# A change to a kernel

A Trainium2 kernel in raw Bass. Each change is traced through the code before it is run; then its result is given, and at the end why.

## The inputs

From the reference program:

~~~python
D_MODEL = 1024
BATCH = 1
SEQ = 512
DEPTH = 1
MEM_LEN = 256
HEAD_DIM = 64
N_DIFF_HEADS = 4
DIFF_V_DIM = 2 * HEAD_DIM
N_FOX_HEADS = 8
N_MEM_HEADS = 4
MEM_HEAD_DIM = D_MODEL // N_MEM_HEADS
D_FF = 4 * D_MODEL
N_BUCKETS = 32
MAX_DISTANCE = 128
Q_BLOCK = 128
EPS = 1e-6
DIFF_QK_W = N_DIFF_HEADS * 2 * HEAD_DIM
DIFF_V_W = N_DIFF_HEADS * DIFF_V_DIM
FOX_W = N_FOX_HEADS * HEAD_DIM
IN_SPLITS = [DIFF_QK_W, DIFF_QK_W, DIFF_V_W, FOX_W, FOX_W, FOX_W, N_FOX_HEADS, D_MODEL, D_MODEL]
IN_COLS = int(sum(IN_SPLITS))
IN_OFFSETS = [int(v) for v in np.cumsum(IN_SPLITS)[:-1]]
DEPTH_2 = 2
N_EVEN = (DEPTH_2 + 1) // 2
N_ODD = DEPTH_2 // 2
XA_HEADS = 4
XA_HEAD_DIM = D_MODEL // XA_HEADS
POOL_W = D_MODEL // 2
POOL_WINDOWS = (2, 4, 8, 16)
N_POOL_GROUPS = len(POOL_WINDOWS)
POOL_GROUP = POOL_W // N_POOL_GROUPS
CONV_W = D_MODEL // 2
CONV_K = 31
MLA_HEADS = 16
QK_NOPE = 64
QK_ROPE = 32
V_HEAD = 64
Q_LORA = 384
KV_LORA = 256
ROPE_THETA = 10000.0
D_FF_2 = 2816
def setup_inputs(seed=0):
    out = dict(first_inputs(seed))
    for name, value in second_inputs(seed + 1).items():
        if name != "x":
            out[name + "_2"] = value
    return out
def setup_inputs(seed=0):
    import zlib
    import numpy as np
    out = dict(_drawn_inputs(seed))
    spreads = {}
    factors = {'lambda_k1': 3.832,
     'lambda_q2': 4.063,
     'g_subln': 5.878,
     'g_mix': 3.012,
     'g_mem_q': 8.0,
     'g_mem_kv': 8.0,
     'g_mlp': 3.087,
     'norm_mix_g_2': 6.795,
     'norm_xa_g_2': 8.0,
     'norm_mem_g_2': 8.0,
     'norm_ffn_g_2': 5.169,
     'ffn_conv_b_2': 8.0,
     'pool_scale_2': 8.0,
     'conv_dw_b_2': 8.0,
     'conv_ln_g_2': 8.0,
     'conv_ln_b_2': 34.835,
     'mla_q_norm_g_2': 8.0,
     'mla_kv_norm_g_2': 8.0,
     'final_norm_g_2': 8.422}
    for name, (base, spread) in spreads.items():
        noise = np.random.default_rng([zlib.crc32(name.encode()), seed]).standard_normal(out[name].shape)
        drawn = base * np.exp(spread * noise) if base else spread * noise
        out[name] = __import__('jax').numpy.asarray(drawn.astype(out[name].dtype))
    for name, factor in factors.items():
        out[name] = (out[name] * factor).astype(out[name].dtype)
    return out
~~~

## The kernel

This version passes the check below. Parts that the changes do not touch are left out, as marked.

~~~python
from contextlib import ExitStack
import numpy as np
import concourse.bass as bass
from concourse import mybir
ALU = mybir.AluOpType
ACT = mybir.ActivationFunctionType
F32 = mybir.dt.float32
FR = mybir.dt.float32r
BF16 = mybir.dt.bfloat16
I32 = mybir.dt.int32
AX_X = mybir.AxisListType.X
P = 128
T = 512
TT = T // P
D = 1024
KD = D // P
MEM = 256
MT = MEM // P
# ... lines 19 to 23 left out
XA_HEADS = 4
# ... lines 25 to 32 left out
def constants():
    keep = np.zeros((P, P + 66), np.float32)
# ... lines 35 to 48 left out
class Ring:
    def __init__(self):
        self.who = []
        self.base = {}
    def add(self, name, who):
        self.base[name] = len(self.who)
        self.who += list(who)
    def done(self, g):
# ... lines 57 to 65 left out
def attention_events(name, heads, lag, extra):
    ev = []
    n = heads * TT
    pending = []
    for step in range(n + lag):
# ... lines 71 to 75 left out
        if pending and pending[0][0] <= step:
            h = pending.pop(0)[1]
            ev.append(("V", h, 0))
            if "M" in extra:
                ev.append(("M", h, 0))
        if step >= lag:
# ... lines 82 to 88 stand in the diff
            ev.append(("M", h, 0))
    return ev
class Plan:
    def __init__(self):
        self.L = Ring()
        self.S = Ring()
        self.blocks = []
        self.block_end = []
        self.block_base = {}
        self.events = {}
    def weights(self, name, src, nk, cols, places, groups_each):
        self.block_base[name] = len(self.blocks)
# ... lines 101 to 103 left out
def make_plan():
    p = Plan()
    L, S = p.L, p.S
# ... lines 107 to 110 left out
    def feat(name, src, who, cols, row=0, nk=8, width=256, chunk=P):
        per = width // chunk
        L.add(name, who * (per * len(cols)))
        p.weights(name, src, nk, width, [(row, c) for c in cols], per)
# ... lines 115 to 144 left out
        p.events[name] = (ev, at)
    attention("diff", DIFF_HEADS, 3, "v", 2, extra="M")
    def gates(tag, col, out):
        for half in (0, 1):
# ... lines 149 to 171 left out
    def mlp(name, nf, up, up_who, down, second=None):
        L.base[name] = len(L.who)
        p.block_base[name] = len(p.blocks)
# ... lines 175 to 202 left out
    mlp("ffn0", FF2 // 256, [("ffn_w_up_2:0", FF2, "a"), ("ffn_w_up_2:0", 0, "v")], None, "ffn_w_down_2:0")
    a_norm()
    feat("dq", "mla_w_dq_dkv_2", "v", [0, 256])
    L.add("dq2", "vv")
    p.weights("dq2", "mla_w_dq_dkv_2", 8, 160, [(0, 512)], 2)
# ... lines 208 to 214 stand in the diff
        attention(f"mla{half}", 8, 3, "a", 1)
    feat("mla_o", "mla_w_o_2", "v", [0, 256, 512, 768])
    cross(2, "xa_wq_2:1", "xa_wkv_2:1", "xa_wo_2:1")
    a_norm()
    mlp("ffn1", FF2 // 256, [("ffn_w_up_2:1", FF2, "a"), ("ffn_w_up_2:1", 0, "v")], None, "ffn_w_down_2:1")
# ... lines 220 to 224 left out
ROUND = 12582912.0
TWO_PI = (6.28125, 2029 * 2.0 ** -20, 2 * np.pi - 6.28125 - 2029 * 2.0 ** -20)
PI32 = 3.1415925
TAPS = 4 * CONV_K
U = {"diff": 0, "fox": 16, "xa0": 48, "xa1": 64, "mla0": 80, "mla1": 112, "xa2": 144}
# ... lines 230 to 248 left out
def build(nc, A, out):
    plan = make_plan()
    L, S = plan.L, plan.S
    COL, NCOL = vector_columns()
# ... lines 253 to 265 left out
    def weight(name):
        name, _, layer = name.partition(":")
        a = A[name]
        return a[int(layer or 0)] if len(a.shape) == 3 else a
    with ExitStack() as ctx:
# ... lines 271 to 279 left out
        keep = sb("keep", [P, P + 66])
# ... lines 281 to 297 left out
        arena = sb("arena", [P, 22016])
        def ar(off, *shape):
            n = int(np.prod(shape))
            assert off + n <= 22016
            v = arena[:, off:off + n]
            if len(shape) == 2:
# ... lines 304 to 314 stand in the diff
        bias8, nck = ar(R0 + 12288, 4, T), ar(R0 + 14336, 2, T)
        merged, sg = ar(R0, 8, T), ar(R0 + 4096, 4, T)
        x_st = ar(R0, TT, D)
        once = ar(R0 + 4096, 768)
        v_st = ar(R0 + 4864, 4, P)
        rel = arena[0:32, R0 + 5376:R0 + 5380]
        lams = ar(R0 + 5400, 4, 64)
        rrow = arena[0:4, R0 + 5700:R0 + 6340]
        bias_up = ar(4096, 4, T)
        fz, fm, fe, flg, fone, fmin = (arena[0:8, o:o + T] for o in (0, 512, 1024, 1536, 2048, 2560))
        cum = sb("cum", [8, T])[:, :]
# ... lines 326 to 334 stand in the diff
        GW, UW = T + CONV_K - 1, T + 16
        gl, up_ = ar(R0, 4, GW), ar(R0 + 2168, 4, UW)
        cvt, sgb = ar(R0 + 4280, 4, T), ar(R0 + 6328, 2, T)
        pw_a, pw_b = ar(R0 + 7352, UW), ar(R0 + 7880, UW)
        pooled = ar(R0 + 8408, 4, T)
        pool_wt = ar(R0 + 10456, 4, P)
        ptmp = ar(R0 + 10968, 16)
# ... lines 342 to 351 stand in the diff
        ps_l = [ctx.enter_context(nc.psum_tensor(f"ps_l{i}", [P, T], F32)) for i in range(4)]
        ps_s = [ctx.enter_context(nc.psum_tensor(f"ps_s{i}", [P, T], F32)) for i in range(4)]
        ld_keep, ld_once, ld_vec, ld_x, ld_small = (sem(s) for s in ("ld_keep", "ld_once", "ld_vec", "ld_x", "ld_small"))
        ld_bias, ld_mem, ld_pw, ld_pos, st_out = (sem(s) for s in ("ld_bias", "ld_mem", "ld_pw", "ld_pos", "st_out"))
        w_loaded = [sem("w_loaded0"), sem("w_loaded1")]
        w_hi_made, w_lo_made = sem("w_hi_made"), sem("w_lo_made")
        l_full, s_full = sem("l_full"), sem("s_full")
        l_free = {"v": sem("l_free_v"), "a": sem("l_free_a")}
# ... lines 360 to 365 left out
        forget_m, forget_l, cum_ready = sem("forget_m"), sem("forget_l"), sem("cum_ready")
# ... lines 367 to 372 left out
        ang_r, sincos, c_sq, c_acc, c_rs, c_h, c_hi, c_lo = (
            sem(s) for s in ("ang_r", "sincos", "c_sq", "c_acc", "c_rs", "c_h", "c_hi", "c_lo"))
        rope_k, rope_q, kpe_put = sem("rope_k"), sem("rope_q"), sem("kpe_put")
        n_vec_dmas = sum((COL[v] + n // P - 1) // P - COL[v] // P + 1 for v, n in VECTORS)
        def wait_group(e, ring, g, i=None, dg=0):
            e.wait_ge(l_full if ring is L else s_full, lin(lambda r: g + 1 + r * dg, i))
        def wait_read(e, ring, g, i=None, dg=0):
            free = l_free if ring is L else s_free
            who = ring.who[g if i is None else g + dg * (i if isinstance(i, int) else 1)]
            e.wait_ge(free[who], lin(lambda r: ring.done(g + r * dg)[1], i))
# ... lines 383 to 385 left out
        def bank(ring, g):
            return (ps_l if ring is L else ps_s)[g % 4]
# ... lines 388 to 399 left out
        def _(sp):
# ... lines 401 to 412 left out
            for name, size in VECTORS:
                v = flat(name).rearrange("(r p) -> r p", p=P)
                r, n = COL[name], size // P
                done = 0
# ... lines 417 to 421 left out
            def load_block(b):
                src, nk, c, r0, c0 = plan.blocks[b]
                if b >= 2:
                    sp.wait_ge(w_hi_made, b - 1)
                    sp.wait_ge(w_lo_made, b - 1)
                w = weight(src)[r0:r0 + nk * P, c0:c0 + c].rearrange("(k p) c -> p k c", p=P)
                sp.dma_start(wview(w_raw, b % 2, nk, c), w).then_inc(w_loaded[b % 2], 16)
            def load_mem(c):
                m = A["mem"] if c == 0 else A["mem_2"]
                sp.dma_start(mem_st, m[0].rearrange("(t p) d -> p t d", p=P)).then_inc(ld_mem, 16)
            load_block(0)
            load_block(1)
            sp.wait_ge(setup_v, 3)
            wait_read(sp, S, S.base["table"])
            sp.dma_start(scratch, rrow).then_inc(ld_bias, 16)
            sp.wait_ge(ld_bias, 16)
# ... lines 438 to 440 left out
            BB = plan.block_base
            def load_range(b0, b1):
                for b in range(max(2, b0), b1):
                    load_block(b)
            load_range(0, BB["proj_b0"])
            wait_group(sp, L, plan.events["fox"][1]["V", FOX_HEADS - 1, 0])
            load_mem(0)
# ... lines 448 to 461 stand in the diff
            for j in range(8):
                wait_read(sp, L, L.base["out"] + j)
                sp.dma_start(out[0].rearrange("(t p) d -> p t d", p=P)[:, :, j * P:(j + 1) * P],
                             o_st[:, :, j * P:(j + 1) * P]).then_inc(st_out, 16)
            sp.wait_ge(st_out, 16 * 8)
        @block.gpsimd
        def _(pool):
# ... lines 469 to 477 left out
        def _(pe):
# ... lines 479 to 508 left out
            def tok(b, g, nk, c, xs, tiles):
                wait_block(b)
                h, l = wview(w_hi, b % 2, nk, c), wview(w_lo, b % 2, nk, c)
                for t in range(tiles):
                    claim(pe, L, g + t)
                    for k in range(nk):
                        xh, xl = xs(k)
                        q = slice(t * P, (t + 1) * P)
                        ins = mm3(bank(L, g + t)[:, 0:c], h[:, k, :], l[:, k, :], xh[:, q], xl[:, q],
                                  k == 0, k == nk - 1, swap=True)
                    ins.then_inc(l_full, 1)
            def xa(k):
# ... lines 521 to 559 left out
            stage("qk_a", xa, ready=h_ready(0))
            g = S.base["flip"]
            pe.wait_ge(ld_bias, 16 * 5)
            for h in range(DIFF_HEADS):
                claim(pe, S, g + h)
# ... lines 565 to 573 stand in the diff
            for k in range(KD):
# ... lines 575 to 580 stand in the diff
            for t in range(TT):
                ins = pe.transpose(bank(S, g)[:, 8 * t:8 * t + 8], cum[:, t * P:(t + 1) * P], ident[0:8, 0:8])
            ins.then_inc(s_full, 1)
            def attention(name, score, values, before=None, turned=None, subln=None, keys=None):
                ev, at = plan.events[name]
# ... lines 586 to 597 left out
            def causal_turn(ubase, buf):
                def turned(g, h, i):
                    claim(pe, L, g)
                    u = TT * h + i
                    pe.wait_ge(u_p, ubase + u + 1)
                    for k in range(i + 1):
                        ins = turn(bank(L, g)[:, k * P:(k + 1) * P], buf(h, i)[:, k * P:(k + 1) * P])
                    ins.then_inc(l_full, 1)
                return turned
            def causal_values(name, rows, vt):
                at = plan.events[name][1]
                def values(g, h):
# ... lines 610 to 617 stand in the diff
            def diff_score(g, h, i):
                if h == 0 and i == 0:
                    wait_read(pe, L, L.base["v_ab"] + 15)
                n = P * (i + 1)
                for s in (0, 1):
                    claim(pe, S, g + s)
                    r = slice(64 * s, 64 * s + 64)
                    pe.matmul(bank(S, g + s)[:, 0:n], qa[r, h, i * P:(i + 1) * P], ka[r, h, 0:n],
                              start=True, stop=True).then_inc(s_full, 1)
            def diff_subln(g, h):
                claim(pe, S, g)
                pe.wait_ge(sub_sq, h + 1)
# ... lines 630 to 636 stand in the diff
                    if half == 0:
                        wait_first()
# ... lines 639 to 655 left out
            attention("fox", fox_score,
                      causal_values("fox", lambda h: slice(64 * (h % 2), 64 * (h % 2) + 64),
                                    lambda h, k: vb[:, k, h * 64:(h + 1) * 64]),
                      turned=causal_turn(U["fox"], lambda h, i: s_buf[:, i, :]), keys=fox_keys)
            gates("b", lambda: wait_read(pe, L, plan.events["fox"][1]["V", FOX_HEADS - 1, 0]))
            stage("w_o", xa, ready=lambda k: pe.wait_ge(m_lo, k + 1))
# ... lines 662 to 674 left out
            def cross(c, k_norm):
# ... lines 676 to 690 left out
                def turned(g, h, i):
                    claim(pe, L, g)
                    u = TT * h + i
                    pe.wait_ge(u_p, U[f"xa{c}"] + u + 1)
# ... lines 695 to 697 left out
                def values(g, h):
                    wait_read(pe, L, at["T", h, TT - 1])
                    for d in (0, 1):
# ... lines 701 to 707 stand in the diff
                    wait_read(pe, L, at["V", k // 2, 0] + k % 2)
                stage(f"xo{c}", xa, ready=o_ready)
            def mlp(name, nf, n_up, k_norm, lo_base):
                b0, g0 = plan.block_base[name], L.base[name]
# ... lines 712 to 776 left out
            for half in (0, 1):
                for j in (0, 1):
                    feat(plan.block_base[f"uq{half}{j}"], L.base[f"uq{half}{j}"], 3, 384, xa,
                         (lambda k: pe.wait_ge(c_lo, k + 1)), chunks=[(96 * q, 96) for q in range(4)])
                b, g = plan.block_base[f"uk{half}"], L.base[f"uk{half}"]
                wait_block(b)
                pe.wait_ge(c_lo, 5)
# ... lines 784 to 799 left out
                        ins = mm3(o, vh_, vl_, xh[:, q], xl[:, q], k == 0, k == 1, swap=True)
                    ins.then_inc(l_full, 1)
# ... lines 802 to 809 stand in the diff
                attention(f"mla{half}", score,
                          causal_values(f"mla{half}", lambda h: slice(64 * (h % 2), 64 * (h % 2) + 64),
                                        lambda h, k: vh[:, k, h * 64:(h + 1) * 64]),
                          turned=causal_turn(U[f"mla{half}"], lambda h, i: s_buf[:, i, :]))
            def mo_ready(k):
                half, h = (0, 2 * k + 1) if k < 4 else (1, 2 * (k - 4) + 1)
                wait_read(pe, L, plan.events[f"mla{half}"][1]["V", h, 0])
# ... lines 817 to 828 left out
        def _(act):
# ... lines 830 to 837 left out
            def step(ins):
                steps[0] += 1
                ins.then_inc(a_step, 1)
            def sync():
                act.wait_ge(a_step, steps[0])
# ... lines 843 to 883 left out
            def norm_rstd(k):
# ... lines 885 to 887 left out
                act.activation(rst, bank(S, g)[:, :], ACT.Ln, bias=eps_col).then_inc(s_free["a"], 1)
                wait_read(act, S, g)
                act.activation(rst, rst, ACT.Exp, scale=-0.5).then_inc(n_rstd, 1)
            def norm_hi(k, between=()):
                for n in range(KD):
                    act.wait_ge(n_h, 8 * k + n + 1)
                    act.activation(A_hi[:, n, :], h32[:, n % 2, :], ACT.Copy).then_inc(n_hi, 1)
# ... lines 895 to 899 left out
            norm_hi(0)
            act.wait_ge(setup_v, 9)
# ... lines 902 to 916 stand in the diff
                    u = plan.events[name][1]
                    if h >= 2:
                        act.wait_ge(l_full, u["V", h - 2, 0] + (2 if name[0] == "x" else 1))
# ... lines 920 to 928 stand in the diff
                g = at[kind, h, i]
                if kind == "S":
                    n = P * (i + 1)
# ... lines 932 to 938 stand in the diff
                    tc(g, h, i)
                if kind == "V":
# ... lines 941 to 944 left out
                if kind == "M":
                    wait_group(act, S, g)
                    act.activation(nck[:, h % 2, :], bank(S, g)[:, :], ACT.Ln, bias=eps_col).then_inc(s_free["a"], 1)
                    wait_read(act, S, g)
                    act.activation(nck[:, h % 2, :], nck[:, h % 2, :], ACT.Exp, scale=-0.5).then_inc(sub_rs, 1)
                    wait_read(act, L, at["V", h, 0])
                    act.activation(B_hi[:, h, :], bias8[:, h, :], ACT.Copy).then_inc(o_hi, 1)
            def mem_rstd(c):
                act.wait_ge(ld_mem, 16 * (c + 1))
                for t in range(MT):
                    act.activation(mem_junk, mem_st[:, t, :], ACT.Square, accum_out=mem_s[:, t:t + 1])\
                        .then_inc(mem_ss, 1)
                    act.wait_ge(mem_ss, (MT + 1) * c + t + 1)
                act.activation(mem_s[:, 2:4], mem_s[:, 0:2], ACT.Ln, bias=eps_col, scale=1.0 / D).then_inc(mem_ss, 1)
                act.wait_ge(mem_ss, (MT + 1) * (c + 1))
                act.activation(mem_s[:, 4:6], mem_s[:, 2:4], ACT.Exp, scale=-0.5).then_inc(mem_rs, 1)
# ... lines 961 to 974 left out
            for kind, h, i in ev:
# ... lines 976 to 984 left out
                if kind == "V":
# ... lines 986 to 989 left out
                    act.activation(B_hi[r, h // 2, :], bank(L, g)[r, :], ACT.Copy).then_inc(o_hi, 1)
# ... lines 991 to 994 left out
            for n in range(KD):
                act.wait_ge(m_ready, n + 1)
                act.activation(A_hi[:, n, :], merged[:, n, :], ACT.Copy).then_inc(m_hi, 1)
# ... lines 998 to 1008 left out
            def cross(c, k_norm, after):
                if c != 1:
                    mem_keys(c)
                norm_rstd(k_norm)
                norm_hi(k_norm, [mem_values(c, v) for v in range(2 if c == 1 else 0, 4)])
# ... lines 1014 to 1022 stand in the diff
                    if kind == "S":
                        u = TT * h + i
                        act.wait_ge(u_nm, NM[f"xa{c}"] + u + 1)
# ... lines 1026 to 1031 left out
                    if kind == "V":
                        for d in (0, 1):
                            wait_group(act, L, g + d)
                            act.activation(A_hi[:, 2 * h + d, :], bank(L, g + d)[:, :], ACT.Copy).then_inc(o_hi, 1)
                hi_and_squares(f"xo{c}", 4, after)
            def mlp_up(f, b, g, ub, hb, i=None):
                for c in (0, 1):
                    wait_group(act, L, g + c, i, 20)
                    act.activation(r32[:, c, :], bank(L, g + c)[:, :], ACT.Relu).then_inc(l_free["a"], 1)
                hi(b + 2, i, 4)
                for c in (0, 1):
                    act.wait_ge(up_f, lin(lambda r: ub + 2 * f + c + 1 + 4 * r, i))
                    act.activation(B_hi[:, 2 * (f % 2) + c, :], f32[:, c, :], ACT.Copy).then_inc(up_hi, 1)
# ... lines 1045 to 1047 left out
            def mlp(k_norm, after):
# ... lines 1049 to 1139 left out
            for q in range(4):
                act.wait_ge(ln_y, q + 1)
                act.activation(ly[:, q, :], cvt[:, q, :], ACT.Silu,
                               bias=cols[:, COL["conv_ln_b_2"] + q:COL["conv_ln_b_2"] + q + 1]).then_inc(ln_s, 1)
            for q in range(4):
                act.wait_ge(ln_s, q + 1)
                act.activation(A_hi[:, q, :], ly[:, q, :], ACT.Copy).then_inc(yb_hi, 1)
# ... lines 1147 to 1152 left out
            act.wait_ge(ang_r, 1)
            act.activation(sinT[64:96, :], sinT[64:96, :], ACT.Sin).then_inc(sincos, 1)
            act.wait_ge(ang_r, 2)
            act.activation(cosT[64:96, :], cosT[64:96, :], ACT.Sin).then_inc(sincos, 1)
            just_hi("dq", 2)
            hi(plan.block_base["dq2"] + 2)
            for n in range(5):
                wait_read(act, L, L.base["dq"] + n)
# ... lines 1161 to 1164 left out
            for j in (0, 1):
                wait_group(act, S, g + j)
                act.activation(crst[:, j, :], bank(S, g + j)[:, :], ACT.Ln, bias=eps_col).then_inc(s_free["a"], 1)
                wait_read(act, S, g + j)
                act.activation(crst[:, j, :], crst[:, j, :], ACT.Exp, scale=-0.5).then_inc(c_rs, 1)
# ... lines 1170 to 1185 stand in the diff
                    act.activation(kh[0:64, q, :], bank(L, g + q)[0:64, :], ACT.Copy).then_inc(l_free["a"], 1)
                for t in range(TT):
                    wait_group(act, L, g + 8 + t)
                    act.activation(vh[:, t, :], bank(L, g + 8 + t)[:, :], ACT.Copy).then_inc(l_free["a"], 1)
                hi(plan.block_base[f"uk{half}"] + 2)
# ... lines 1191 to 1193 left out
                for kind, h, i in ev:
# ... lines 1195 to 1205 left out
                    if kind == "V":
                        r = slice(64 * (h % 2), 64 * (h % 2) + 64)
                        wait_group(act, L, g)
                        dst = A_hi if half else B_hi
                        act.activation(dst[r, h // 2, :], bank(L, g)[r, :], ACT.Copy).then_inc(o_hi, 1)
# ... lines 1211 to 1222 left out
        def _(dve):
            steps = [0]
            def step(ins):
                steps[0] += 1
                ins.then_inc(v_step, 1)
                return steps[0]
            def sync():
                dve.wait_ge(v_step, steps[0])
# ... lines 1231 to 1316 left out
            dve.tensor_scalar(fmin, fz, 0.0, None, ALU.min).then_inc(forget_m, 1)
            dve.tensor_scalar(fone, fz, -1.0, None, ALU.mult).then_inc(forget_m, 1)
            dve.wait_ge(forget_m, 2)
            dve.tensor_tensor(fm, fz, fone, ALU.min).then_inc(forget_m, 1)
            dve.wait_ge(forget_m, 3)
            step(dve.memset(fone, 1.0))
            dve.wait_ge(forget_l, 2)
            step(dve.tensor_tensor(fmin, fmin, flg, ALU.subtract))
            sync()
            dve.tensor_tensor_scan(cum, fone, fmin, 0.0, ALU.mult, ALU.add).then_inc(cum_ready, 1)
            g = S.base["cum"]
            wait_group(dve, S, g)
            dve.tensor_scalar(ck8, bank(S, g)[:, 0:TT * 8], 8.0, None, ALU.mult).then_inc(s_free["v"], 1)
            dve.tensor_scalar(cum, cum, -8.0, None, ALU.mult).then_inc(cum_ready, 1)
            ev, at = plan.events["diff"]
            def combine(h, i):
                n = P * (i + 1)
                u = 2 * (TT * h + i)
                dve.wait_ge(u_exp, u + 2)
                a, b = u % 8, u % 8 + 1
# ... lines 1337 to 1343 stand in the diff
                                         op1=ALU.add).then_inc(u_p, 1)
            for kind, h, i in ev:
                g = at[kind, h, i]
                n = P * (i + 1)
                if kind == "S":
                    for s in (0, 1):
                        u = 2 * (TT * h + i) + s
# ... lines 1351 to 1357 stand in the diff
                        u = 2 * (TT * h + i) + s
                        wait_read(dve, S, g + s)
                        dve.tensor_scalar(nm[:, u % 8:u % 8 + 1], mx[:, u % 8:u % 8 + 1], -0.125, None, ALU.mult)\
# ... lines 1361 to 1365 left out
                if kind == "M":
# ... lines 1367 to 1369 left out
                    dve.scalar_tensor_tensor(out=bias8[:, h, :], in0=bank(L, gv)[:, :], scalar=g08,
                                             in1=nck[:, h % 2, :], op0=ALU.mult, op1=ALU.mult)\
                        .then_inc(l_free["v"], 1)
# ... lines 1373 to 1376 left out
            def gates(tag, half):
                g = L.base[f"proj_{tag}{half}"]
                for j in range(4):
# ... lines 1380 to 1382 left out
                    dst = merged[:, n, :] if tag == "a" else s_buf[:, j, :]
# ... lines 1384 to 1430 left out
            def half_values(name, hi_t, lo_t):
                def values(g, h):
# ... lines 1433 to 1435 left out
                    dve.tensor_tensor(lo_t[r, h // 2, :], bank(L, g)[r, :], hi_t[r, h // 2, :].bitcast(F32),
                                      ALU.subtract).then_inc(l_free["v"], 1)
                return values
            walk("fox", FOX_HEADS, fox_scores, lambda h, i: dve.wait_ge(u_exp, 32 + TT * h + i + 1),
# ... lines 1440 to 1447 left out
            gates("b", 1)
            for n in range(KD):
# ... lines 1450 to 1461 stand in the diff
                    wait_group(dve, L, g + n // 2)
                    dve.wait_ge(mem_hi, 8 * c + 2 * (n // 2) + 2)
                    o = slice(MEM * (n % 2), MEM * (n % 2) + MEM)
                    ins = dve.scalar_tensor_tensor(
# ... lines 1466 to 1468 left out
                    if n % 2:
                        ins.then_inc(l_free["v"], 1)
                        if c == 1:
                            taps(4)
            def cross(c, k_norm, after):
# ... lines 1474 to 1485 left out
                def values(g, h):
                    for d in (0, 1):
                        wait_group(dve, L, g + d)
                        dve.wait_ge(o_hi, OH[name] + 2 * h + d + 1)
# ... lines 1490 to 1496 stand in the diff
                b = L.base["mlp"]
                nf, ub = FF1 // 256, UPB["mlp"]
                def up(f, g, i=None):
                    for c in (0, 1):
# ... lines 1501 to 1503 left out
                        dve.tensor_tensor(f32[:, c, :], r32[:, c, :], r32[:, c, :], ALU.mult).then_inc(up_f, 1)
# ... lines 1505 to 1546 left out
            def taps(count):
                for k in range(tap_n[0], min(tap_n[0] + count, TAPS)):
# ... lines 1549 to 1553 left out
                    else:
                        dve.wait_ge(tap, k - 1)
                        ins = dve.scalar_tensor_tensor(out=cvt[:, q, :], in0=gl[:, q, j:j + T], scalar=w,
# ... lines 1557 to 1559 left out
            for q, w in enumerate(WINDOWS):
                wait_read(dve, L, L.base["pool_u"] + q)
                src, st, d = up_[:, q, :], 0, 1
                for n in range(q + 1):
                    st += d
                    dst = (pw_a, pw_b)[n % 2]
                    step(dve.tensor_tensor(dst[:, st:UW], src[:, st:UW], src[:, st - d:UW - d], ALU.add))
                    sync()
                    src, d = dst, 2 * d
# ... lines 1569 to 1611 left out
            def ffn(name, layer, k_norm, after):
# ... lines 1613 to 1619 left out
                def up(f, g, i=None):
# ... lines 1621 to 1632 left out
                    for c in (0, 1):
# ... lines 1634 to 1638 left out
                        dve.tensor_tensor(f32[:, c, :], bank(L, g + 2 + c)[:, :], sl[:, c, :], ALU.mult)\
                            .then_inc(l_free["v"], 1)
# ... lines 1641 to 1646 left out
                def down(g, i=None):
                    for n in range(KD):
                        wait_group(dve, L, g + n, i, 24)
                        dve.tensor_tensor(x[:, n, :], bank(L, g + n)[:, :], x[:, n, :], ALU.add)\
                            .then_inc(l_free["v"], 1)
# ... lines 1652 to 1661 left out
                        down(g + 4, i)
                rep(dve, (nf - 1) // 2, body)
# ... lines 1664 to 1718 stand in the diff
                gcol = col("mla_q_norm_g_2", n) if j == 0 else col("mla_kv_norm_g_2", n - 3)
                dve.scalar_tensor_tensor(out=cc[:, n, :], in0=cc[:, n, :], scalar=gcol, in1=crst[:, j, :],
                                         op0=ALU.mult, op1=ALU.mult).then_inc(c_h, 1)
            for n in range(5):
# ... lines 1723 to 1736 stand in the diff
                    u, n = TT * h + i, P * (i + 1)
                    wait_group(dve, S, g)
                    step(dve.reduce_max(mx[:, u % 8:u % 8 + 1], bank(S, g)[:, 0:n], AX_X))
                    sync()
                    dve.tensor_scalar(nm[:, u % 8:u % 8 + 1], mx[:, u % 8:u % 8 + 1], -96.0 ** -0.5, None, ALU.mult)\
                        .then_inc(u_nm, 1)
                walk(name, 8, scores, lambda h, i, at=at: wait_read(dve, S, at["S", h, i]), s_buf,
# ... lines 1744 to 1773 left out
~~~

## The check

Each version is built for the chip and then run in the instruction-level simulator with its race detector on. The run must end, and the outputs must be finite and agree with the reference within bounds. A version can fail by a data race, a semaphore race, a deadlock, NaN or inf, wrong values, a read of memory that it has not written, or a refusal by the build. The simulator fills memory that was never written with NaN and refuses most reads of bytes that still belong to an earlier tile.

## Change 1, to the kernel above

~~~diff
--- before.py
+++ after.py
@@ -82,7 +82,7 @@
             h, i = divmod(step - lag, TT)
             ev.append(("T", h, i))
             if i == TT - 1:
-                pending.append((step + 1, h))
+                pending.append((step + 2, h))
     for _, h in pending:
         ev.append(("V", h, 0))
         if "M" in extra:
@@ -208,7 +208,7 @@
     S.add("c_norm", "aa")
     for half in (0, 1):
         for j in (0, 1):
-            L.add(f"uq{half}{j}", "v" * 4)
+            L.add(f"uq{half}{j}", "a" * 4)
             p.weights(f"uq{half}{j}", "mla_w_uq_2", 3, 384, [(0, 768 * half + 384 * j)], 4)
         L.add(f"uk{half}", "a" * 12)
         p.weights(f"uk{half}", "mla_w_ukv_2", 2, 1024, [(0, 1024 * half)], 12)
@@ -304,11 +304,12 @@
                 v = v.rearrange("p (a b) -> p a b", a=shape[0])
             return v
         sq, acc, rst, h32 = ar(0, 2, T), ar(1024, T), ar(1536, T), ar(2048, 2, T)
-        s_buf = ar(0, 8, T)
-        PT_OFF = [0, 512, 896, 1152]
-        def pt(h, k, q0, n):
-            o = 4096 + 1280 * (h % 2) + PT_OFF[k] + q0 - P * k
-            return arena[:, o:o + n]
+        s_buf = ar(0, 4, T)
+        def s_diff(i, s):
+            o = P * (i * (i + 1)) + s * P * (i + 1)
+            return arena[:, o:o + P * (i + 1)]
+        def pt(h):
+            return ar(2560 + 2048 * (h % 2), TT, T)
         R0 = 6656
         qa, ka, va = ar(R0, 4, T), ar(R0 + 2048, 4, T), ar(R0 + 4096, 4, T)
         qb, kb, vb = ar(R0 + 6144, 4, T), ar(R0 + 8192, 4, T), ar(R0 + 10240, 4, T)
@@ -326,9 +327,8 @@
         kT, qT, vM = ar(R0 + 2168, 8, MEM), ar(R0 + 4280, 8, T), ar(R0 + 8952, 2, D)
         mem_st, mem_junk = ar(R0 + 6328, 2, D), ar(R0 + 11512, D)
         p_x = ar(0, 4, MEM)
-        def ptx(h, m, q0, n):
-            o = 4096 + 1024 * (h % 2) + 512 * m + q0
-            return arena[:, o:o + n]
+        def ptx(h):
+            return ar(4096 + 1024 * (h % 2), MT, T)
         r32, f32 = ar(R0, 2, T), ar(R0 + 1024, 2, T)
         gp = ar(R0 + 2048, 2, T + 2)
         cv, sl = ar(R0 + 3200, 2, T), ar(R0 + 4224, 2, T)
@@ -342,10 +342,10 @@
         lmu, lrs, ly = ar(R0 + 11000, T), ar(R0 + 12536, T), ar(R0 + 13048, 4, T)
         qh, kh, vh = ar(R0, 8, T), ar(R0 + 4096, 8, T), ar(R0 + 8192, 4, T)
         cosT, sinT = ar(R0 + 10240, T), ar(R0 + 10752, T)
-        kpe, rop, rsh = ar(R0 + 11264, T), ar(R0 + 11776, 2, T), ar(R0 + 12800, 2, T)
+        kpe, rsh = ar(R0 + 11264, T), ar(R0 + 11776, 4, T)
         cc = ar(R0, 5, T)
-        posi = arena[:, R0 + 4096:R0 + 4608].bitcast(I32)
-        ang, nrn = ar(R0 + 4608, T), ar(R0 + 5120, T)
+        posi = arena[:, R0 + 7680:R0 + 8192].bitcast(I32)
+        ang, nrn = ar(R0 + 8192, T), ar(R0 + 8704, T)
         cacc = ar(R0 + 5632, 2, T)
         crst = ar(R0 + 6656, 2, T)
         o_st = ar(R0, TT, D)
@@ -448,14 +448,14 @@
             load_range(BB["proj_b0"], BB["mlp"] + 3)
             wait_group(sp, L, L.base["mlp"])
             sp.dma_start(pool_wt, A["pool_w_2"][0].rearrange("g p d -> p g d")).then_inc(ld_pw, 16)
-            load_range(BB["mlp"] + 3, BB["pc_out_a"] + 1)
+            load_range(BB["mlp"] + 3, BB["pc_out_a"] + 2)
             wait_group(sp, L, L.base["pool_w"] + 3)
             sp.wait_ge(glu_r, 4)
             load_mem(1)
-            load_range(BB["pc_out_a"] + 1, BB["dq"] + 2)
-            wait_read(sp, L, L.base["dq"] - 1)
+            load_range(BB["pc_out_a"] + 2, BB["xo1"] + 2)
+            wait_group(sp, L, plan.events["xa1"][1]["V", XA_HEADS - 1, 0] + 1)
             sp.dma_start(posi[64:96, :], A["positions_2"].to_broadcast([32, T])).then_inc(ld_pos, 16)
-            load_range(BB["dq"] + 2, BB["mla_o"] + 2)
+            load_range(BB["xo1"] + 2, BB["mla_o"] + 2)
             wait_group(sp, L, plan.events["mla1"][1]["V", 7, 0])
             load_mem(2)
             load_range(BB["mla_o"] + 2, NB)
@@ -565,9 +565,6 @@
                 pe.matmul(bank(S, g + h)[:, :], once[:, 0:P], bias_up[:, h, :], start=True, stop=True)\
                     .then_inc(s_full, 1)
             stage("qk_b", xa)
-            b, g = plan.block_base["v_ab"], L.base["v_ab"]
-            for j in range(4):
-                tok(b + j, g + 4 * j, 8, 256, xa, TT)
             g = S.base["forget"]
             claim(pe, S, g)
             pe.wait_ge(setup_v, 5)
@@ -575,6 +572,9 @@
                 ins = mm3(bank(S, g)[0:8, :], wf_hi[:, k, :], wf_lo[:, k, :], A_hi[:, k, :], A_lo[:, k, :],
                           k == 0, k == KD - 1)
             ins.then_inc(s_full, 1)
+            b, g = plan.block_base["v_ab"], L.base["v_ab"]
+            for j in range(4):
+                tok(b + j, g + 4 * j, 8, 256, xa, TT)
             g = S.base["cum"]
             claim(pe, S, g)
             pe.wait_ge(cum_ready, 1)
@@ -610,8 +610,7 @@
                     claim(pe, L, g)
                     wait_read(pe, L, at["T", h, TT - 1])
                     for k in range(TT):
-                        n = T - k * P
-                        ins = pe.matmul(bank(L, g)[rows(h), k * P:T], vt(h, k), pt(h, k, k * P, n),
+                        ins = pe.matmul(bank(L, g)[rows(h), k * P:T], vt(h, k), pt(h)[:, k, k * P:T],
                                         start=k == 0, stop=k == TT - 1)
                     ins.then_inc(l_full, 1)
                 return values
@@ -630,7 +629,7 @@
                 pe.matmul(bank(S, g)[:, :], avg[128][:, :], nck[:, h % 2, :], start=True, stop=True)\
                     .then_inc(s_full, 1)
             attention("diff", diff_score, causal_values("diff", lambda h: slice(0, P), lambda h, k: va[:, k, h * P:(h + 1) * P]),
-                      turned=causal_turn(U["diff"], lambda h, i: s_buf[:, 2 * (i % 4), :]), subln=diff_subln)
+                      turned=causal_turn(U["diff"], lambda h, i: s_diff(i, 0)), subln=diff_subln)
             def gates(tag, wait_first):
                 for half in (0, 1):
                     stage(f"gate_{tag}{half}", xa, nb=2)
@@ -701,7 +700,7 @@
                         claim(pe, L, g + d)
                         for m in range(MT):
                             ins = pe.matmul(bank(L, g + d)[:, :], vM[:, m, h * 256 + d * P:h * 256 + (d + 1) * P],
-                                            ptx(h, m, 0, T), start=m == 0, stop=m == MT - 1)
+                                            ptx(h)[:, m, :], start=m == 0, stop=m == MT - 1)
                         ins.then_inc(l_full, 1)
                 attention(f"xa{c}", score, values, turned=turned)
                 def o_ready(k):
@@ -802,8 +801,8 @@
                 at = plan.events[f"mla{half}"][1]
                 def score(g, h, i, half=half):
                     if i == 0:
-                        pe.wait_ge(rope_q, 8 * half + h + 1)
-                        pe.wait_ge(kpe_put, 8 * half + h + 1)
+                        pe.wait_ge(rope_q, 2 * half + h // 4 + 1)
+                        pe.wait_ge(kpe_put, half + 1)
                     if h == 0 and i == 0:
                         wait_read(pe, L, L.base[f"uk{half}"] + 11)
                     masked_score(g, i, [(qh[0:96, h, i * P:(i + 1) * P], kh[0:96, h, :])])
@@ -902,15 +901,15 @@
             act.activation(lam_t[:, 2:4], lam_t[:, 0:2], ACT.Exp).then_inc(setup_a, 1)
             block_copies("qk_a", 4, 2, lambda j: qa[:, j, :] if j < 4 else ka[:, j - 4, :])
             block_copies("qk_b", 4, 2, lambda j: qb[:, j, :] if j < 4 else kb[:, j - 4, :])
+            act.wait_ge(forget_m, 3)
+            act.activation(fe, fm, ACT.Exp).then_inc(forget_l, 1)
+            act.wait_ge(forget_l, 1)
+            act.activation(flg, fe, ACT.Ln, bias=1.0).then_inc(forget_l, 1)
             def v_dst(j):
                 blk, t = divmod(j, 4)
                 v = va if blk < 2 else vb
                 return v[:, t, 256 * (blk % 2):256 * (blk % 2) + 256]
             block_copies("v_ab", 4, 4, v_dst, cols=256)
-            act.wait_ge(forget_m, 3)
-            act.activation(fe, fm, ACT.Exp).then_inc(forget_l, 1)
-            act.wait_ge(forget_l, 1)
-            act.activation(flg, fe, ACT.Ln, bias=1.0).then_inc(forget_l, 1)
             def turned_copy(name, pt_):
                 def t(g, h, i):
                     wait_group(act, L, g)
@@ -920,9 +919,8 @@
                     pt_(g, h, i)
                 return t
             def causal_copy(g, h, i):
-                for k in range(i + 1):
-                    ins = act.activation(pt(h, k, i * P, P), bank(L, g)[:, k * P:(k + 1) * P], ACT.Copy)
-                ins.then_inc(l_free["a"], 1)
+                tiles = bank(L, g)[:, 0:(i + 1) * P].rearrange("p (k q) -> p k q", q=P)
+                act.activation(pt(h)[:, 0:i + 1, i * P:(i + 1) * P], tiles, ACT.Copy).then_inc(l_free["a"], 1)
             ev, at = plan.events["diff"]
             tc = turned_copy("diff", causal_copy)
             for kind, h, i in ev:
@@ -932,7 +930,7 @@
                     for s in (0, 1):
                         u = 2 * (TT * h + i) + s
                         act.wait_ge(u_nm, NM["diff"] + u + 1)
-                        b_ = s_buf[:, 2 * (i % 4) + s, 0:n]
+                        b_ = s_diff(i, s)
                         act.activation(b_, b_, ACT.Exp, bias=nm[:, u % 8:u % 8 + 1], scale=0.125,
                                        accum_out=ls[:, u % 8:u % 8 + 1]).then_inc(u_exp, 1)
                 if kind == "T":
@@ -1014,9 +1012,8 @@
                 block_copies(f"xq{c}", 4, 2, lambda j: qT[:, j, :])
                 ev, at = plan.events[f"xa{c}"]
                 def copy(g, h, i):
-                    for m in range(MT):
-                        ins = act.activation(ptx(h, m, i * P, P), bank(L, g)[:, m * P:(m + 1) * P], ACT.Copy)
-                    ins.then_inc(l_free["a"], 1)
+                    tiles = bank(L, g)[:, 0:MEM].rearrange("p (m q) -> p m q", q=P)
+                    act.activation(ptx(h)[:, :, i * P:(i + 1) * P], tiles, ACT.Copy).then_inc(l_free["a"], 1)
                 tc = turned_copy(f"xa{c}", copy)
                 for kind, h, i in ev:
                     g = at[kind, h, i]
@@ -1170,16 +1167,19 @@
             for n in range(5):
                 act.wait_ge(c_h, n + 1)
                 act.activation(A_hi[:, n, :], cc[:, n, :], ACT.Copy).then_inc(c_hi, 1)
-            act.wait_ge(rope_k, 1)
             for half in (0, 1):
-                if half:
-                    wait_group(act, L, plan.events["mla0"][1]["V", 7, 0])
-                for h in range(8):
-                    if half == 0 and h == 0:
+                for j in (0, 1):
+                    g = L.base[f"uq{half}{j}"]
+                    if not half and not j:
                         act.wait_ge(c_lo, 5)
-                    act.activation(kh[64:96, h, :], kpe[64:96, :], ACT.Copy).then_inc(kpe_put, 1)
-                for j in (0, 1):
+                    for q in range(4):
+                        wait_group(act, L, g + q)
+                        act.activation(qh[0:96, 4 * j + q, :], bank(L, g + q)[0:96, :], ACT.Copy)\
+                            .then_inc(l_free["a"], 1)
                     hi(plan.block_base[f"uq{half}{j}"] + 2)
+                act.wait_ge(rope_k, 1)
+                act.activation(kh[64:96, :, :], kpe[64:96, :].unsqueeze(1).broadcast_to((32, 8, T)), ACT.Copy)\
+                    .then_inc(kpe_put, 1)
                 g = L.base[f"uk{half}"]
                 for q in range(8):
                     wait_group(act, L, g + q)
@@ -1337,7 +1337,7 @@
                 step(dve.reciprocal(rl[:, a:a + 2], ls[:, a:a + 2]))
                 sync()
                 step(dve.tensor_tensor(rl[:, b:b + 1], rl[:, b:b + 1], lam_neg, ALU.mult))
-                p1, p2 = s_buf[:, 2 * i, 0:n], s_buf[:, 2 * i + 1, 0:n]
+                p1, p2 = s_diff(i, 0), s_diff(i, 1)
                 step(dve.tensor_scalar(p1, p1, rl[:, a:a + 1], None, ALU.mult))
                 sync()
                 dve.scalar_tensor_tensor(out=p1, in0=p2, scalar=rl[:, b:b + 1], in1=p1, op0=ALU.mult,
@@ -1351,7 +1351,7 @@
                         wait_group(dve, S, g + s)
                         if h:
                             wait_group(dve, L, at["T", h - 1, i])
-                        dve.tensor_tensor_reduce(s_buf[:, 2 * i + s, 0:n], bank(S, g + s)[:, 0:n],
+                        dve.tensor_tensor_reduce(s_diff(i, s), bank(S, g + s)[:, 0:n],
                                                  bias8[:, h, T - n:T], 1.0, -3e38, ALU.add, ALU.max,
                                                  mx[:, u % 8:u % 8 + 1]).then_inc(s_free["v"], 1)
                     for s in (0, 1):
@@ -1450,12 +1450,45 @@
                 dve.wait_ge(m_hi, n + 1)
                 dve.tensor_tensor(A_lo[:, n, :], merged[:, n, :], A_hi[:, n, :].bitcast(F32), ALU.subtract)\
                     .then_inc(m_lo, 1)
-            def residual(g, k):
+            r = slice(64, 96)
+            def angle_steps():
+                dve.wait_ge(ld_pos, 16)
+                step(dve.tensor_copy(ang[r, :], posi[r, :]))
+                sync()
+                yield
+                step(dve.tensor_scalar(ang[r, :], ang[r, :], keep[r, P + 64:P + 65], None, ALU.mult))
+                sync()
+                yield
+                for dst, quarter, shift in ((sinT, 0.0, 0.0), (cosT, 0.25, float(np.pi / 2))):
+                    step(dve.tensor_scalar(nrn[r, :], ang[r, :], float(np.float32(1 / (2 * np.pi))), quarter,
+                                           ALU.mult, ALU.add))
+                    sync()
+                    step(dve.tensor_scalar(nrn[r, :], nrn[r, :], ROUND, None, ALU.add))
+                    sync()
+                    yield
+                    step(dve.tensor_scalar(nrn[r, :], nrn[r, :], -ROUND, None, ALU.add))
+                    sync()
+                    src = ang
+                    for part in TWO_PI:
+                        step(dve.scalar_tensor_tensor(out=dst[r, :], in0=nrn[r, :], scalar=-float(part),
+                                                      in1=src[r, :], op0=ALU.mult, op1=ALU.add))
+                        sync()
+                        src = dst
+                        if part != TWO_PI[1]:
+                            yield
+                    step(dve.tensor_scalar(dst[r, :], dst[r, :], shift, PI32, ALU.add, ALU.min))
+                    sync()
+                    dve.tensor_scalar(dst[r, :], dst[r, :], -PI32, None, ALU.max).then_inc(ang_r, 1)
+            def residual(g, k, fill=iter(())):
                 def add(n):
+                    if n:
+                        next(fill, None)
                     wait_group(dve, L, g + n)
                     dve.tensor_tensor(x[:, n, :], bank(L, g + n)[:, :], x[:, n, :], ALU.add).then_inc(l_free["v"], 1)
                 wait_read(dve, L, g - 1)
                 with_acc(k, add)
+                for _ in fill:
+                    pass
             def mem_keys(c):
                 g = L.base[f"memT{c}"]
                 for n in range(KD):
@@ -1490,7 +1523,7 @@
                         dve.tensor_tensor(A_lo[:, 2 * h + d, :], bank(L, g + d)[:, :],
                                           A_hi[:, 2 * h + d, :].bitcast(F32), ALU.subtract).then_inc(l_free["v"], 1)
                 walk(name, XA_HEADS, scores, lambda h, i: wait_read(dve, S, at["S", h, i]), p_x, lambda i: MEM, values)
-                residual(L.base[f"xo{c}"], after)
+                residual(L.base[f"xo{c}"], after, *([angle_steps()] if c == 1 else []))
             residual(L.base["w_o"], 1)
             cross(0, 1, 2)
             def mlp():
@@ -1664,55 +1697,31 @@
                 residual(b + 4 + 12 * (nf - 1), after)
             ffn("ffn0", 0, 6, 7)
             norm_h(7)
-            r = slice(64, 96)
-            dve.wait_ge(ld_pos, 16)
-            step(dve.tensor_copy(ang[r, :], posi[r, :]))
-            sync()
-            step(dve.tensor_scalar(ang[r, :], ang[r, :], keep[r, P + 64:P + 65], None, ALU.mult))
-            sync()
-            def reduced(dst, quarter, shift):
-                step(dve.tensor_scalar(nrn[r, :], ang[r, :], float(np.float32(1 / (2 * np.pi))), quarter,
-                                       ALU.mult, ALU.add))
-                sync()
-                step(dve.tensor_scalar(nrn[r, :], nrn[r, :], ROUND, None, ALU.add))
-                sync()
-                step(dve.tensor_scalar(nrn[r, :], nrn[r, :], -ROUND, None, ALU.add))
-                sync()
-                src = ang
-                for part in TWO_PI:
-                    step(dve.scalar_tensor_tensor(out=dst[r, :], in0=nrn[r, :], scalar=-float(part), in1=src[r, :],
-                                                  op0=ALU.mult, op1=ALU.add))
-                    sync()
-                    src = dst
-                step(dve.tensor_scalar(dst[r, :], dst[r, :], shift, PI32, ALU.add, ALU.min))
-                sync()
-                dve.tensor_scalar(dst[r, :], dst[r, :], -PI32, None, ALU.max).then_inc(ang_r, 1)
-            reduced(sinT, 0.0, 0.0)
-            reduced(cosT, 0.25, float(np.pi / 2))
             for n in range(5):
                 wait_group(dve, L, L.base["dq"] + n)
                 dve.tensor_copy(cc[:, n, :], bank(L, L.base["dq"] + n)[:, :]).then_inc(l_free["v"], 1)
-            g = L.base["dq2"] + 1
-            wait_group(dve, L, g)
-            dve.tensor_copy(kpe[r, :], bank(L, g)[0:32, :]).then_inc(l_free["v"], 1)
             for a, n, first in ((0, 1, True), (0, 2, False), (1, 4, True)):
                 dve.wait_ge(c_sq, n + 1)
                 if n == 2:
                     dve.wait_ge(c_acc, 1)
                 other = h32[:, (n - 1) % 2, :] if first else cacc[:, a, :]
                 dve.tensor_tensor(cacc[:, a, :], other, h32[:, n % 2, :], ALU.add).then_inc(c_acc, 1)
+            g = L.base["dq2"] + 1
+            wait_group(dve, L, g)
+            dve.tensor_copy(kpe[r, :], bank(L, g)[0:32, :]).then_inc(l_free["v"], 1)
             dve.wait_ge(sincos, 2)
             step(dve.tensor_scalar(sinT[r, :], sinT[r, :], keep[r, P + 65:P + 66], None, ALU.mult))
             SWAP = [16 + q for q in range(16)] + list(range(16))
-            def rope(v, j, done):
-                step(dve.stream_shuffle(rsh[r, j, :], v, SWAP))
-                step(dve.tensor_tensor(rop[r, j, :], v, cosT[r, :], ALU.mult))
+            def rope(v, n, done):
+                turned = rsh[r, 0:n, :]
+                cos, sin = (t[r, :].unsqueeze(1).broadcast_to((32, n, T)) for t in (cosT, sinT))
+                step(dve.stream_shuffle(turned, v, SWAP))
                 sync()
-                step(dve.tensor_tensor(rsh[r, j, :], rsh[r, j, :], sinT[r, :], ALU.mult))
+                step(dve.tensor_tensor(v, v, cos, ALU.mult))
+                step(dve.tensor_tensor(turned, turned, sin, ALU.mult))
                 sync()
-                dve.tensor_tensor(v, rop[r, j, :], rsh[r, j, :], ALU.add).then_inc(done, 1)
+                dve.tensor_tensor(v, v, turned, ALU.add).then_inc(done, 1)
             wait_read(dve, L, g)
-            rope(kpe[r, :], 0, rope_k)
             for n in range(5):
                 j = n // 3
                 dve.wait_ge(c_rs, j + 1)
@@ -1723,14 +1732,15 @@
                 dve.wait_ge(c_hi, n + 1)
                 dve.tensor_tensor(A_lo[:, n, :], cc[:, n, :], A_hi[:, n, :].bitcast(F32), ALU.subtract)\
                     .then_inc(c_lo, 1)
-            dve.wait_ge(c_lo, 5)
+            rope(kpe[r, :].unsqueeze(1), 1, rope_k)
             for half in (0, 1):
-                for q in range(8):
-                    g = L.base[f"uq{half}0"] + q
-                    wait_group(dve, L, g)
-                    dve.tensor_copy(qh[0:96, q, :], bank(L, g)[0:96, :]).then_inc(l_free["v"], 1)
-                    wait_read(dve, L, g)
-                    rope(qh[r, q, :], q % 2, rope_q)
+                for j in (0, 1):
+                    wait_read(dve, L, L.base[f"uq{half}{j}"] + 3)
+                    if j or half:
+                        dve.wait_ge(rope_q, 2 * half + j)
+                    else:
+                        dve.wait_ge(rope_k, 1)
+                    rope(qh[r, 4 * j:4 * j + 4, :], 4, rope_q)
                 name = f"mla{half}"
                 at = plan.events[name][1]
                 def scores(g, h, i):
~~~

### Trace

1. Hunks in order.
 - `pending` step+1 to step+2: V/M event order, L ring numbering.
 - `uq` groups: reader "v" to "a".
 - `s_buf` shrinks to 4 slots; new `s_diff`; `pt` becomes a square per head; `ptx` becomes a view.
 - `rop` removed, `rsh` has 4 slots; `posi`, `ang`, `nrn` move to R0+7680..9216.
 - SP: load ranges shift, and the `posi` DMA goes before `xo1`'s later blocks.
 - PE and ACT: forget gate before `v_ab`.
 - PE: `pt`, `ptx`, `s_diff` operands; `rope_q`/`kpe_put` thresholds.
 - ACT: one strided copy per turn; `uq` evacuation; one broadcast `kpe` copy.
 - DVE: `s_diff`; angle generator inside `residual`; `kpe` copy later; batched `rope`.

2. Event order, lag 3. T(h,3) falls at step 4h+6, so V(h) is emitted at step 4h+8, after S(h+2,0) and before T(h+1,1). Does the two-deep `pt` still hold? T(h+2,0) comes at step 4h+11, after V(h), and ACT waits `l_full` for V(h-2) before writing. For four diff heads, V(0) is at 8, V(2) at 16, and V(3) comes from the tail loop. All engines walk the same list. M(h) overwrites `bias8[:, h, :]`, whose last score use is S(h,3) at step 4h+3. PE pausing in M for `sub_sq` needs DVE past S(h+2,0), whose wait on T(h+1,0) refers to step 4h+7, already issued. No cycle appears.

3. Layout. `s_diff(i,s)`: i=0 at 0 and 128, i=1 at 256 and 512, i=2 at 768 and 1152, i=3 at 1536 and 2048, ending at 2560. `pt(0)` is 2560..4608 and `pt(1)` 4608..6656, exactly up to R0. No overlap. `fmin` (2560..3072) now lies under `pt(0)`, and `fone` under `s_diff(3,1)`. Their last reader is the scan, which increments `cum_ready`; PE waits for that before the transposes that DVE awaits by `wait_group(dve, S, g)`. `bias_up` is read by the flip matmuls, earlier on PE.

4. `h32[1]` is 2560..3072, formerly free during fox and mla. Can a norm touch it while `pt(0)` lives? DVE reads it for `c_acc`; `c_rs`, `c_h`, `c_lo` and the `uq` projections all follow from that before any mla turn. After fox or mla, norms follow output projections, which PE issues after the V matmuls; the Trainium skill's TensorE page says matmuls start and complete in program order. Ordered.

5. Is any unwritten `pt` read? The copy for tile i writes `pt(h)[:, 0:i+1, iP:(i+1)P]`. The matmul reads row k over `k*P:T`, that is tiles i>=k. For k=0 all four writes serve; for k=3 only i=3 does. Every element was written. `ptx` occupies the same bytes as before and both m rows are filled. The multi-dimensional ACT copies step partitions only through dim 0, as SBUF operands require.

6. Forget moved. PE needs `A_hi`/`A_lo`, the S bank and `setup_v`, none of which comes from `v_ab`. ACT's wait on `forget_m` 3 comes after `qk_b`'s copies, so PE can already reach forget. PE then runs `v_ab` while ACT does Exp and Ln, then the copies. PE stalls at most on a claim, and ACT resumes after DVE, which needs only the forget bank in the printed chain. `forget_l` 2 is still awaited by DVE. The DVE lines before it are omitted; no printed line there depends on `v_ab`.

7. SP loads. Block `pc_out_a+1` waits `w_hi_made >= pc_out_a`, hence conversion of `pc_out_a-1`, before `load_mem(1)` is issued. Could that conversion need the memory? SP's following wait is `pool_w+3`, and the range previously covered `pc_out_a`. The plan lines between are omitted; on the printed lines no mem wait precedes. For `xo1+1` the condition is conversion through `xo1-1`, the block just before `xo1`, which no attention V is seen to gate. The V wait needs no later load, so the `posi` DMA is reached.

8. `posi` bytes R0+7680..8192, `ang` ..8704, `nrn` ..9216, and `cosT`/`sinT` R0+10240..11264 overlay `qT` (..8376) and `vM` (8952..11000). SP waits for `V` of head 3 plus 1, the last cross matmul group, so `qT` and `vM` are spent; DVE waits `ld_pos` 16. Does ffn0 destroy the angles before ACT's Sin? Its buffers `f32`, `gp`, `cv`, `sl` end at R0+5248. `cc`, `cacc` and `crst` end at R0+7680. The sine and cosine arguments survive.

9. Generator count: two yields, then three per table, eight in all. `add` advances it at n=1..7, and `for _ in fill` runs the remainder. Every read-after-write pair has a `sync`, including between yields. `ang_r` reaches 2. The empty default iterator can be shared. `r` is slice(64, 96); no printed line in that scope rebinds it before use.

10. ACT `uq` copies: `qh` R0..4096 overlays `cc` R0..2560. The first copy follows `act.wait_ge(c_lo, 5)`, so DVE's last `cc` read is complete. In half 1 the copy waits for the `uq10` group, issued on PE after mla0's scores and values; that also covers `kh`, replacing the removed wait on V 7. Blocks run uq00, uq01, uk0, uq10, uq11, uk1; each `hi(b + 2)` still follows its block's evacuation, so order is kept.

11. Rope. `wait_read` on group +3 covers four ACT copies. `rsh` reuse: half 0 j=0 waits `rope_k` 1, then `rope_q` 1, 2, 3. Inside, shuffle then `sync` precedes overwriting `v`; both products then `sync`, then the add. The `sinT` scaling is counted in the first `sync`. All SBUF inputs start at partition 64, one quadrant, so the Vector page's hang condition is not met. PE waits `rope_q` 1..4 for head groups of four and `kpe_put` 1, 2; the counts match. Could `rope_k` block ACT? DVE reaches it after `c_lo`, without needing `uq`, so no cycle.

12. The `kpe` copy after `c_acc` keeps DVE's read order dq+0..4, dq2+1. PE's sums need only `cacc`. `wait_read(dve, L, g)` still precedes the rope, with `g` unchanged. `rsh` ends at R0+13824, below the arena limit R0+15360.

13. No fault follows from the printed lines. The riskiest new access is the `posi`/`nrn` write over `qT`/`vM`, closed by `wait_group(sp, L, plan.events["xa1"][1]["V", XA_HEADS - 1, 0] + 1)` and `dve.wait_ge(ld_pos, 16)`. Residual doubt lies in the omitted plan order around `pc_out_a` and the broadcast operands. A pass is forecast.

Verdict before the run: it passes the check (chance of passing: 82 in 100).

### Result

The version passed the check.

## Why change 1 passed

A near version failed with a data race:

~~~text
RaceCondition: Single-core race (core 0)
WRITE(arena) without proper synchronization with prior op READ(arena) which is DVE instruction #1396, but this WRITE is only synchronized with DVE instructions through #1395.
Prior Instruction I-17716 : DVE TensorTensor wait:S[c_hi]>=4 out=[dt.float32r@a_lo_set+1536:[[4096, 128], [1, 512]]] in=[dt.float32@arena_set+8192:[[22016, 128], [1, 512]], dt.float32@a_hi_set+1536:[[4096, 128], [1, 512]]] op=AluOpType.subtract  update:S[c_lo]++1
[cut]
~~~

From that version to this one:

~~~diff
--- before.py
+++ after.py
@@ -83,5 +83,5 @@
             ev.append(("T", h, i))
             if i == TT - 1:
-                pending.append((step + 1, h))
+                pending.append((step + 2, h))
     for _, h in pending:
         ev.append(("V", h, 0))
@@ -1171,4 +1171,6 @@
                 for j in (0, 1):
                     g = L.base[f"uq{half}{j}"]
+                    if not half and not j:
+                        act.wait_ge(c_lo, 5)
                     for q in range(4):
                         wait_group(act, L, g + q)
~~~

It holds because ACT may not write `qh` until DVE has finished with `cc`. Both start at R0 (6656): `qh = ar(R0, 8, T)`, `cc = ar(R0, 5, T)`. The change moves the `qh` copies from DVE, which had its own `dve.wait_ge(c_lo, 5)`, to ACT. That DVE wait is removed, and `act.wait_ge(c_lo, 5)` now stands before the first copy instead of before the `kpe` copy.

The group wait alone does not cover this. The `uq` projection contracts three k tiles, and PE waits `c_lo` k+1 for them, so `l_full` proves only `c_lo` 3. Tiles 3 and 4 of `cc` may still be unread.

The near version lacks that line. The message's prior read is at arena offset 8192 = 6656 + 3·512, which is `cc[:, 3, :]`, in the subtraction that writes `A_lo` at +1536 and waits `c_hi` 4. The write was ordered only through #1395, one instruction before the read #1396. The write is not printed; likely it is the first copy into `qh[0:96, 3, :]`, the same columns. With `c_lo` 5 awaited, all five subtractions are complete.

The rule comes from the message: a write must be ordered after an earlier read of the same bytes by another engine.

On a chip. No chip run of this version is shown, and a pass in the simulator leaves that open.

The trace in hindsight. The forecast was right. Step 10 decided it: it sets `qh` over `cc` (R0..R0+2560) and closes the pair with `act.wait_ge(c_lo, 5)`, the line the near version lacks. It does not say why the group wait falls short: that proves only `c_lo` 3. Step 13 named the `posi`/`nrn` write as riskiest; the near version broke at step 10's place instead.

Steps 6 and 7 rested partly on left-out lines: the DVE lines before the forget gate and the plan order around `pc_out_a` and `xo1`. The pass settles, for the simulator, that these orders do not deadlock and that the broadcast operands build.

To carry over. When copies move to another engine and overwrite a buffer that shares bytes with an operand, check how many tiles the producer's wait really covers: here a three-tile projection proved three of five reads done, and a separate wait for five was needed.
